# A change to a kernel

A Trainium2 kernel in raw Bass. Each change is traced through the code before it is run; then its result is given, and at the end why.

## The inputs

From the reference program:

~~~python
D_MODEL = 1024
BATCH = 1
SEQ = 512
DEPTH = 2
DEC_BATCH = 8
DEC_SEQ = 4
PAST_LEN = 1024
PAGE_SIZE = 128
M_HEADS = 4
M_HEAD_DIM = D_MODEL // 8
M_WIDTH = M_HEADS * M_HEAD_DIM
CONV_WIDTH = 4
M_CHUNK = 64
A_HEAD_DIM = 64
A_HEADS = (D_MODEL // 2) // A_HEAD_DIM
A_KV_HEADS = A_HEADS // 2
A_GROUP = A_HEADS // A_KV_HEADS
A_WIDTH = A_HEADS * A_HEAD_DIM
A_KV_WIDTH = A_KV_HEADS * A_HEAD_DIM
IDX_HEADS = 8
IDX_DIM = 64
TOPK_MAX = 256
Q_BLOCK = 128
ROPE_THETA = 10000.0
D_FF = ((8 * D_MODEL // 3 + 255) // 256) * 256
NORM_EPS = 1e-6
PROJ_SPLITS = (M_WIDTH, M_WIDTH, M_WIDTH, M_WIDTH, M_HEADS, M_HEADS,
               A_WIDTH, A_KV_WIDTH, A_KV_WIDTH, IDX_HEADS * IDX_DIM, IDX_DIM, IDX_HEADS)
D_IN = sum(PROJ_SPLITS)
MIX_WIDTH = M_WIDTH + A_WIDTH
kernel_name = "hybrid_mlstm_dsa_decoder_step"
_drawn_inputs = setup_inputs
def setup_inputs(seed: int = 0) -> dict:
    key = jax.random.key(seed)
    ks = jax.random.split(key, 24)
    n_pages = PAST_LEN // PAGE_SIZE
    n_used = DEC_BATCH * n_pages
    n_pool = n_used + n_used // 4
    def nrm(k, shape, scale=1.0):
        return scale * jax.random.normal(k, shape, jnp.float32)
    page_table = jax.random.permutation(ks[5], n_pool)[:n_used].reshape(DEC_BATCH, n_pages).astype(jnp.int32)
    b_gate = jnp.concatenate([nrm(ks[13], (DEPTH, M_HEADS), 0.1),
                              3.0 + nrm(ks[14], (DEPTH, M_HEADS), 0.5)], axis=-1)
    return {
        "x_prompt": nrm(ks[0], (BATCH, SEQ, D_MODEL)),
        "x_sample": nrm(ks[1], (DEC_BATCH, DEC_SEQ, D_MODEL)),
        "cache_k": nrm(ks[2], (DEPTH, n_pool, PAGE_SIZE, A_KV_HEADS, A_HEAD_DIM)),
        "cache_v": nrm(ks[3], (DEPTH, n_pool, PAGE_SIZE, A_KV_HEADS, A_HEAD_DIM)),
        "cache_kidx": nrm(ks[4], (DEPTH, n_pool, PAGE_SIZE, IDX_DIM)),
        "page_table": page_table,
        "state_C": nrm(ks[6], (DEPTH, DEC_BATCH, M_HEADS, M_HEAD_DIM, M_HEAD_DIM), 0.1),
        "state_n": nrm(ks[7], (DEPTH, DEC_BATCH, M_HEADS, M_HEAD_DIM), 0.1),
        "state_m": nrm(ks[8], (DEPTH, DEC_BATCH, M_HEADS)),
        "state_conv": nrm(ks[9], (DEPTH, DEC_BATCH, CONV_WIDTH - 1, 2 * M_WIDTH)),
        "g_mix": 1.0 + nrm(ks[10], (DEPTH, D_MODEL), 0.1),
        "w_in": nrm(ks[11], (DEPTH, D_MODEL, D_IN), D_MODEL ** -0.5),
        "conv_w": nrm(ks[12], (DEPTH, CONV_WIDTH, 2 * M_WIDTH), CONV_WIDTH ** -0.5),
        "b_gate": b_gate,
        "g_mout": 1.0 + nrm(ks[15], (DEPTH, M_WIDTH), 0.1),
        "g_q": 1.0 + nrm(ks[16], (DEPTH, A_HEAD_DIM), 0.1),
        "g_k": 1.0 + nrm(ks[17], (DEPTH, A_HEAD_DIM), 0.1),
        "w_out": nrm(ks[18], (DEPTH, MIX_WIDTH, D_MODEL), MIX_WIDTH ** -0.5),
        "g_ffn": 1.0 + nrm(ks[19], (DEPTH, D_MODEL), 0.1),
        "w_gate_up": nrm(ks[20], (DEPTH, D_MODEL, 2 * D_FF), D_MODEL ** -0.5),
        "w_down": nrm(ks[21], (DEPTH, D_FF, D_MODEL), D_FF ** -0.5),
    }
def setup_inputs(seed=0):
    import zlib
    import numpy as np
    out = dict(_drawn_inputs(seed))
    spreads = {}
    factors = {'g_q': 2.869}
    for name, (base, spread) in spreads.items():
        noise = np.random.default_rng([zlib.crc32(name.encode()), seed]).standard_normal(out[name].shape)
        drawn = base * np.exp(spread * noise) if base else spread * noise
        out[name] = __import__('jax').numpy.asarray(drawn.astype(out[name].dtype))
    for name, factor in factors.items():
        out[name] = (out[name] * factor).astype(out[name].dtype)
    return out
~~~

## The kernel

This version passes the check below. Parts that the changes do not touch are left out, as marked.

~~~python
from contextlib import ExitStack
import concourse.bass as bass
from concourse import mybir
F32 = mybir.dt.float32
I32 = mybir.dt.int32
ACT = mybir.ActivationFunctionType
ALU = mybir.AluOpType
AX = mybir.AxisListType
P = 128
D = 1024
KT = D // P
SEQ = 512
DB, DT = 8, 4
NS = DB * DT
T = SEQ + NS
HALF = T // 2
DEPTH = 2
PAGE = 128
PAGES = 8
PAST = PAGE * PAGES
POOL = DB * PAGES * 5 // 4
MH = 4
KVH, QH, IH, HD = 4, 8, 8, 64
# ... lines 24 to 28 left out
KEYS = PAST + NS
# ... lines 30 to 33 left out
SLABS = ([("small", 0, 80)]
# ... lines 35 to 43 left out
def slots_before(i):
    return sum(SLOTS[kind] for kind, _, _ in SLABS[:i])
STORES = 2 + DB + 1 + 2
CONST = [("ident", P), ("ones", P), ("cos", 160), ("sin", 160), ("bcm", NS), ("blk", DB), ("rep", 2 * P),
# ... lines 48 to 53 left out
def build(nc, A, O):
    ctx = ExitStack()
    with ctx:
        def sb(name, cols, rows=P, dt=F32):
            return ctx.enter_context(nc.sbuf_tensor(name, [rows, cols], dt))
        layer_semaphores = []
        def sem(name, layer=True):
            s = ctx.enter_context(nc.semaphore(name))
            if layer:
                layer_semaphores.append(s)
            return s
        s_kpage_in0 = sem("kpage_in0")
        s_kpage_in1 = sem("kpage_in1")
        s_kpage_in2 = sem("kpage_in2")
        s_kpage_in3 = sem("kpage_in3")
        s_vpage_in0 = sem("vpage_in0")
# ... lines 70 to 75 stand in the diff
        s_out_done = sem("out_done")
        s_kipage_in0 = sem("kipage_in0")
        s_kipage_in1 = sem("kipage_in1")
        s_gate_in = sem("gate_in")
        s_g_in = sem("g_in")
# ... lines 81 to 96 left out
        s_kt_turned = sem("kt_turned")
        s_s_pv = sem("s_pv")
# ... lines 99 to 152 left out
        s_s_log = sem("s_log")
        s_kt_copied = sem("kt_copied")
        s_s_neg = sem("s_neg")
        s_s_exp = sem("s_exp")
        s_s_pt = sem("s_pt")
        s_s_ptc = sem("s_ptc")
# ... lines 159 to 189 left out
        s_sample_mask = sem("sample_mask")
        s_s_logits = sem("s_logits")
        s_s_norm = sem("s_norm")
        s_mix_ready = sem("mix_ready")
        s_dve_chain = sem("dve_chain")
# ... lines 195 to 203 left out
        ring = sb("ring", 2 * 4096)
        proj = sb("proj", 13860)
        rawr = sb("rawr", 3 * 571)
        cq = sb("cq", KT * T)
        qk2 = sb("qk2", 4096)
        kiT = sb("kiT", SEQ)
        pen = sb("pen", 3 * SEQ)
        R4 = sb("R4", 4224)
        pen_s = sb("pen_s", KEYS, NS)
# ... lines 213 to 223 left out
        pages = sb("pages", DB * PAGES, 1, I32)
        psum = ctx.enter_context(nc.psum_tensor("psum", [P, 8 * 512], F32))
        def ps(bank, n=1):
            return psum[:, 512 * bank:512 * (bank + n)]
        def const(name, rows=P):
            a, n = CAT[name]
            return con[0:rows, a:a + n]
        ident, ones = const("ident"), const("ones")
        xv = x[:, :].rearrange("p (k t) -> p k t", k=KT)
        xnv = xn[:, :].rearrange("p (k t) -> p k t", k=KT)
        cqv = cq[:, :].rearrange("p (k t) -> p k t", k=KT)
        g80 = proj[:, 0:400].rearrange("p (t c) -> p t c", t=5)
        qi = proj[:, 400:3600].rearrange("p (t h d) -> p t h d", t=5, h=10)
        qk = proj[:, 3600:7440].rearrange("p (t h d) -> p t h d", t=5, h=12)
        va = proj[:, 7440:8720].rearrange("p (t c) -> p t c", t=5)
        mv = proj[:, 8720:11300].rearrange("p (t h c) -> p t h c", t=5, h=MH)
        mo = proj[:, 11300:13860].rearrange("p (t c) -> p t c", t=5)
        hid = proj[:, 0:FT * T].rearrange("p (f t) -> p f t", f=FT)
        htok = proj[:, 400:2960].rearrange("p (t h d) -> p t h d", t=5, h=MH)
        kw = xn[:, 0:2560].rearrange("p (t h d) -> p t h d", t=5, h=MH)
        raw = [rawr[:, 571 * m:571 * m + 571] if m < 3 else R4[:, 1369 + 571 * (m - 3):1369 + 571 * (m - 2)] for m in range(8)]
        qiT = qk2[:, 0:2048].rearrange("p (g t) -> p g t", g=4)
        kiTb = qk2[0:HD, 2048:4096].rearrange("p (s c) -> p s c", s=2)
        c0 = qk2[:, :].rearrange("p (b h d) -> p b h d", b=DB, h=MH)
        qT = qk2[:, 0:2048].rearrange("p (g t) -> p g t", g=4)
        kT2 = qk2[:, 2048:4096].rearrange("p (g t) -> p g t", g=4)
        penv = pen[:, :].rearrange("p (j s) -> p j s", j=3)
        gr = cq[0:MH, 0:7 * T].rearrange("p (r t) -> p r t", r=7)
        rm, ra = pen[0:MH, 0:T], pen[0:MH, T:2 * T]
        relu_p = R4[:, 0:1024].rearrange("p (s c) -> p s c", s=2)
        relu_s = R4[:, 0:2 * KEYS].rearrange("p (g c) -> p g c", g=2)
        ki_pages = R4[:, 2400:3424].rearrange("p (s g d) -> p s g d", s=2, g=PAGES)
        wx = R4[0:NS, 3500:3756]
        sd = R4[:, 0:2048].rearrange("p (s t) -> p s t", s=4)
        dtmp = R4[:, 2048:3072].rearrange("p (s t) -> p s t", s=2)
        ct = R4[:, 3072:4096].rearrange("p (s t) -> p s t", s=2)
        kmask = (R4[0:NS, 2048:3072], R4[0:NS, 1024:2048])
# ... lines 261 to 269 left out
        c_end, n_end = R4[:, 3072:3584], R4[0:1, 3584:4096]
# ... lines 271 to 274 left out
        a_score = proj[:, 400:1936].rearrange("p (s c) -> p s c", s=3)
        a_pt = proj[:, 1936:2960].rearrange("p (s c) -> p s c", s=2)
        atok = proj[:, 2960:3472]
        a_neg = small[:, 328:336]
        a_sum = small[:, 336:352].rearrange("p (s h) -> p s h", s=2)
        s_max = small[:, 352:355]
# ... lines 281 to 289 stand in the diff
        mrow = tiny[0:MH, 46:55]
# ... lines 291 to 305 stand in the diff
            kind, _, n = SLABS[i]
            base = 4096 * (i % 2)
            nk = FT if kind == "down" else KT
            cols = 512 if kind == "ffn" else n
            return ring[:, base:base + nk * cols].rearrange("p (k n) -> p k n", k=nk)
# ... lines 311 to 313 left out
        def sync_layer(block, l):
            @block.sync
            def _(sp):
# ... lines 317 to 322 left out
                sp.dma_start(R4[0:24, 3072:4096], A["state_conv"][lay, :, :, :].rearrange("a b j c -> (a b j) c")).then_inc(s_vec_in, 16)
                def load_slab(i):
                    kind, c, n = SLABS[i]
                    sem = s_slab_in_even if i % 2 == 0 else s_slab_in_odd
                    dst = slab_view(i)
                    if i >= 2:
                        sp.wait_ge(s_out_done, slots_before(i - 1))
                    if kind == "small":
                        for a, b, c in ((0, 8, MI), (8, 80, IK)):
                            sp.dma_start(dst[:, :, a:b], w_in[:, :, c:c + b - a].rearrange("a (k p) n -> p (a k) n", p=P)).then_inc(sem, 16)
                    elif kind == "ffn":
                        for a, c in ((0, c), (256, DFF + c)):
                            sp.dma_start(dst[:, :, a:a + 256], w_gu[:, :, c:c + 256].rearrange("a (k p) n -> p (a k) n", p=P)).then_inc(sem, 16)
                    else:
                        w = {"tok": w_in, "conv": w_in, "out": w_out, "down": w_down}[kind]
                        sp.dma_start(dst, w[:, :, c:c + n].rearrange("a (k p) n -> p (a k) n", p=P)).then_inc(sem, 16)
                def page(i):
                    return bass.ds(l * POOL + sp.value_load(pages[0:1, i:i + 1], min_val=0, max_val=POOL - 1), 1)
                def load_index_keys(b):
                    for g in range(PAGES):
                        src = A["cache_kidx"][page(b * PAGES + g), :, :].rearrange("a p d -> p (a d)")
# ... lines 344 to 371 left out
                sp.dma_start(O["v_p"][lay, 0, :, :, :].rearrange("a (t p) h d -> p (a t) (h d)", p=P), va[:, 0:4, :]).then_inc(s_kv_stored, 16)
                sp.dma_start(O["v_s"][lay, :, :, :, :].rearrange("a b t h d -> (a b t) (h d)"), va[0:NS, 4, :]).then_inc(s_kv_stored, 16)
# ... lines 374 to 378 left out
                sp.dma_start(O["m_s"][lay, :, :].rearrange("a b h -> h (a b)"), mrow[:, 1:9], allow_slow_non_contiguous=True).then_inc(s_kv_stored, 16)
                sp.wait_ge(s_out_done, OUT0)
                sp.dma_start(nrow, A["state_n"][lay, :, :, :].rearrange("a b h d -> (a b) (h d)")).then_inc(s_n0_in, 16)
                def load_pages(b, names):
# ... lines 383 to 389 stand in the diff
                sp.wait_ge(s_tail_copied, 1)
                sp.dma_start(O["conv_p"][lay, 0, :, :].rearrange("a j c -> (a j) c"), tail_rows[0:3, :]).then_inc(s_stored, 16)
                sp.dma_start(O["conv_s"][lay, :, :, :].rearrange("a b j c -> (a b j) c"), tail_rows[3:27, :]).then_inc(s_stored, 16)
                load_both(0)
# ... lines 394 to 403 left out
                sp.wait_ge(s_kv_stored, 16 * 8)
                sp.wait_ge(s_hn_ready, 1)
                load_both(2)
                load_both(3)
# ... lines 408 to 422 stand in the diff
        def pool_layer(block, l):
            @block.gpsimd
            def _(pool):
                pool.memset(mv[:, 0:4, :, P:P + 1], 1.0)
# ... lines 427 to 440 left out
                def mask_keys(h):
                    pool.tensor_tensor(kmask[h % 2].rearrange("p (b d) -> p b d", b=DB), kw[0:NS, 4, h, :].unsqueeze(1).broadcast_to([NS, DB, P]),
                                       const("blk", NS).unsqueeze(2).broadcast_to([NS, DB, P]), ALU.mult).then_inc(s_kmask_ready, 1)
# ... lines 444 to 460 left out
        def act_layer(block, l):
            @block.scalar
            def _(act):
                chain = [0]
                def step(ins):
                    chain[0] += 1
                    ins.then_inc(s_act_chain, 1)
                    act.wait_ge(s_act_chain, chain[0])
                def norm(squares, summed, rstd_ready, out):
# ... lines 470 to 474 left out
                    step(act.activation(out, ps(4, 2).rearrange("p (h t) -> p h t", h=2)[:, :, 0:HALF], ACT.Ln,
                                        bias=eps[:, :], scale=1.0 / D))
                    act.activation(out, out, ACT.Exp, scale=-0.5).then_inc(rstd_ready, 1)
# ... lines 478 to 480 left out
                def token_slab(n, parts):
                    for i in range(3):
                        src = slot(n + i).rearrange("p (t c) -> p t c", t=2)
                        for c, m, dst in parts:
                            if i < 2:
                                ins = act.activation(dst[:, 2 * i:2 * i + 2], like(src[:, :, c:c + m], dst, 1), ACT.Copy)
                            else:
                                ins = act.activation(dst[0:NS, 4], like(src[0:NS, 0, c:c + m], dst, 0), ACT.Copy)
                        ins.then_inc(s_out_free, 1)
                def like(src, dst, free):
                    if len(dst.shape) == 3:
                        return src
                    if free:
                        return src.rearrange("p t (h d) -> p t h d", h=dst.shape[2])
                    return src.rearrange("p (h d) -> p h d", h=dst.shape[2])
                def token_group(n, i, m, dst, func):
                    src = slot(n + i).rearrange("p (t c) -> p t c", t=2)
                    if i < 2:
                        ins = act.activation(dst[:, 2 * i:2 * i + 2], like(src[:, :, 0:m], dst, 1), func)
                    else:
                        ins = act.activation(dst[0:NS, 4], like(src[0:NS, 0, 0:m], dst, 0), func)
# ... lines 502 to 505 left out
                rstd = R4[:, 0:T].rearrange("p (h t) -> p h t", h=2)
                norm(s_sq1, s_sum1, s_rstd1, rstd)
                src = slot(0)[:, 0:400].rearrange("p (t c) -> p t c", t=5)
                act.activation(g80[:, 0:4, :], src[:, 0:4, :], ACT.Copy)
                act.activation(g80[0:NS, 4, :], src[0:NS, 4, :], ACT.Copy).then_inc(s_out_free, 1)
# ... lines 511 to 514 left out
                step(act.activation(gr[:, 2, :], gr[:, 2, :], ACT.Exp, scale=-1.0))
                act.activation(gr[:, 2, :], gr[:, 2, :], ACT.Ln, bias=1.0).then_inc(s_gate_log, 1)
                act.wait_ge(s_gate_rows_ready, 1)
                act.activation(gr[:, 4, :], gr[:, 6, :], ACT.Exp, scale=-1.0)
                act.activation(gr[:, 5, 0:SEQ], gr[:, 0, 0:SEQ], ACT.Exp, bias=negM[:, SEQ - 1:SEQ])
                act.activation(gr[:, 5, SEQ:T], gr[:, 5, SEQ:T], ACT.Exp)
                act.activation(winter, winter, ACT.Exp).then_inc(s_gate_exps, 1)
                for i in range(5):
                    act.wait_ge(s_idx_turned, i + 1)
                    act.activation(qiT[:, i, :] if i < 4 else kiT[:, :], ps(4 + i % 2), ACT.Copy).then_inc(s_idx_copied, 1)
                act.wait_ge(s_idx_turned, 6)
                act.activation(qiTs.rearrange("p b (h t) -> p h b t", h=IH),
                               ps(6)[0:HD, 0:256].rearrange("p (h b t) -> p h b t", h=IH, b=DB), ACT.Copy)
                act.activation(kiTs, ps(6)[0:HD, 256:288], ACT.Copy)
                act.activation(wS, ps(7)[:, 0:64].rearrange("p (g c) -> p g c", g=2), ACT.Copy).then_inc(s_idx_copied, 1)
                token_slab(7, [(0, 256, qk[:, :, 8:12, :]), (256, 256, va)])
                for n in range(3 * IH):
# ... lines 532 to 535 left out
                    act.activation(relu_p[:, n % 2, 0:(j + 1) * P], ps(4 + n % 2)[:, 0:(j + 1) * P], ACT.Relu,
                                   scale=HD ** -0.5).then_inc(s_relu_done, 1)
                for u in range(10):
                    if u < DB:
                        b = u
                        for hf in range(2):
                            act.wait_ge(s_kiturn, 2 * b + hf + 1)
                            if b >= 2:
                                act.wait_ge(s_sdots, 2 * (b - 2) + hf + 1)
                            act.activation(kiTb[:, b % 2, 512 * hf:512 * hf + 512], ps(6 + hf)[0:HD, :], ACT.Copy).then_inc(s_kicopy, 1)
                    if u % 5 in (1, 3, 4):
                        if u < 5:
                            token_group(10, u // 2, 512, mv[:, :, :, 0:P], ACT.Copy)
                        else:
                            token_group(13, (u - 5) // 2, 512, mo, ACT.Sigmoid)
                    if u in (3, 7):
# ... lines 552 to 554 left out
                        act.activation(relu_s[:, u // 4, 0:PAST], ps(4, 2), ACT.Relu, scale=HD ** -0.5).then_inc(s_srelu, 1)
                act.wait_ge(s_snew, 1)
                act.activation(relu_s[:, :, PAST:KEYS], ps(6)[:, 0:64].rearrange("p (g c) -> p g c", g=2), ACT.Relu,
                               scale=HD ** -0.5).then_inc(s_srelu, 1)
                act.wait_ge(s_qk_sums, 1)
                for rows, t in ((P, slice(0, 4)), (NS, slice(4, 5))):
                    step(act.activation(small_ss[0:rows, t, :], small_ss[0:rows, t, :], ACT.Ln, bias=eps[0:rows, :], scale=1.0 / HD))
                    ins = act.activation(small_ss[0:rows, t, :], small_ss[0:rows, t, :], ACT.Exp, scale=-0.5)
                ins.then_inc(s_qk_rstd, 1)
                for m in range(8):
# ... lines 565 to 570 left out
                    act.activation(r_[:, 3:3 + HALF], src[:, 0, 0:HALF], ACT.Copy)
                    act.activation(r_[:, 3 + HALF:3 + SEQ], src[:, 1, 0:SEQ - HALF], ACT.Copy)
                    act.activation(r_[:, 3 + SEQ:571].rearrange("p (b c) -> p b c", b=DB)[:, :, 3:7],
                                   src[:, 1, SEQ - HALF:HALF].rearrange("p (b c) -> p b c", b=DB), ACT.Copy).then_inc(s_out_free, 1)
# ... lines 575 to 579 left out
                act.activation(tail_rows, ps(0, 2)[0:27, :], ACT.Copy).then_inc(s_tail_copied, 1)
                for g in range(8):
# ... lines 582 to 584 left out
                    act.activation(ct[:, g % 2, :], ps(g % 2), ACT.Copy).then_inc(s_c0_copied, 1)
                act.wait_ge(s_s_dt, 1)
                act.activation(sds.rearrange("p h t -> p (h t)"), sds.rearrange("p h t -> p (h t)"), ACT.Exp).then_inc(s_s_de, 1)
                for n in range(4 * MH):
                    act.wait_ge(s_dtmp_ready, n + 1)
                    d = dtmp[:, n % 2, P * (n % 4):SEQ]
                    act.activation(d, d, ACT.Exp).then_inc(s_dexp, 1)
                act.wait_ge(s_c_sum, 1)
                act.activation(c_end, ps(2), ACT.Copy)
                act.activation(n_end, ps(3)[0:1, :], ACT.Copy).then_inc(s_c_copied, 1)
                act.wait_ge(s_hsq, 1)
                for rows, t in ((P, slice(0, 4)), (NS, slice(4, 5))):
                    step(act.activation(hss[0:rows, t, :], hss[0:rows, t, :], ACT.Ln, bias=eps[0:rows, :], scale=1.0 / P))
                    ins = act.activation(hss[0:rows, t, :], hss[0:rows, t, :], ACT.Exp, scale=-0.5)
                ins.then_inc(s_hrstd, 1)
                for h in range(MH):
# ... lines 601 to 604 left out
                    act.activation(mixv[:, h, :], ps(2 * (h % 2), 2)[:, 0:T], ACT.Copy).then_inc(s_mix_copied, 1)
                for g in range(8):
                    act.wait_ge(s_qt_turned, g + 1)
                    act.activation(qT[:, g, :] if g < 4 else kT2[:, g - 4, :], ps(4 + g % 2), ACT.Copy).then_inc(s_qt_copied, 1)
                for n in range(4 * QH + 1):
                    if n < 4 * QH:
                        j, h = n // QH, n % QH
# ... lines 612 to 615 left out
                        act.activation(a_score[:, n % 3, 0:w], a_score[:, n % 3, 0:w], ACT.Exp, bias=a_neg[:, n % 4:n % 4 + 1],
                                       scale=HD ** -0.5, accum_out=a_sum[:, j % 2, h:h + 1]).then_inc(s_a_p, 1)
                    if n >= 1:
                        m = n - 1
                        w = (m // QH + 1) * P
                        act.wait_ge(s_pt_turned, m + 1)
# ... lines 622 to 640 stand in the diff
                    if f == 0:
                        act.wait_ge(s_xn2_ready, KT)
                    if f >= 2:
                        act.wait_ge(s_up_free, f - 1)
                    act.activation(sig(f), ps(0, 2).rearrange("p (h t) -> p h t", h=2)[:, :, 0:HALF], ACT.Silu).then_inc(s_gate_silu, 1)
        def tensor_layer(block, l):
            @block.tensor
            def _(pe):
                def slot(n):
                    if n > FFN0 + 1 and n < DOWN0:
                        pe.wait_ge(s_up_free if n % 2 else s_gate_silu, (n - FFN0) // 2)
                    elif n >= DOWN0:
                        pe.wait_ge(s_out_free, n - 1 - 2 * FT)
                    elif n >= 2:
# ... lines 655 to 670 left out
                def feature_tile(i, n, c, src):
# ... lines 672 to 675 left out
                    for k in range(nk):
                        if n == FFN0:
                            pe.wait_ge(s_xn2_ready, k + 1)
                        for hf in range(2):
                            mm = pe.matmul(out[:, 512 * hf:512 * hf + HALF], w[:, k, c:c + P],
                                           src[:, k, HALF * hf:HALF * hf + HALF], start=(k == 0), stop=(k == nk - 1))
                    mm.then_inc(s_out_done, 1)
                def sum_squares(squares, k):
                    pe.wait_ge(squares, k + 1)
                    for hf in range(2):
                        mm = pe.matmul(ps(4 + hf)[:, 0:HALF], ones, cqv[:, k, HALF * hf:HALF * hf + HALF],
# ... lines 687 to 689 left out
                pe.transpose(ps(6)[:, 0:80], vec[0:80, :], ident[0:80, 0:80])
                for m in range(8):
                    mm = pe.transpose(ps(7)[:, 24 * m:24 * m + 24], R4[0:24, 3072 + P * m:3072 + P * m + P], ident[0:24, 0:24])
# ... lines 693 to 709 left out
                for q in range(2):
                    for c, r, t in [(c, r, t) for t, (c, r) in enumerate(TILES)]:
                        mm = pe.transpose(ps(4 + 2 * q, 2)[0:MH, c:c + r], g80[0:r, t, MH * q:MH * q + MH], ident[0:r, 0:r])
# ... lines 713 to 716 left out
                for g in range(5):
                    if g >= 2:
                        pe.wait_ge(s_idx_copied, g - 1)
                    for t in range(4):
                        mm = pe.transpose(ps(4 + g % 2)[:, P * t:P * t + P], qi[:, t, 2 * g:2 * g + 2, :].rearrange("p h d -> p (h d)"), ident)
                    mm.then_inc(s_idx_turned, 1)
                for h in range(IH + 1):
                    pe.transpose(ps(6)[0:HD, NS * h:NS * h + NS], qi[0:NS, 4, h, :], ident[0:NS, 0:NS])
                pe.wait_ge(s_w_spread, 1)
                for g in range(2):
                    mm = pe.transpose(ps(7)[:, NS * g:NS * g + NS], wx[:, P * g:P * g + P], ident[0:NS, 0:NS])
# ... lines 728 to 731 left out
                for t, (c, r) in enumerate(TILES):
                    for q, row in enumerate((0, 4, 5)):
                        pe.transpose(ps(6)[0:r, 12 * t + MH * q:12 * t + MH * q + MH], gr[:, row, c:c + r], ident[0:MH, 0:MH])
                pe.transpose(ps(6)[0:NS, 60:64], winter, ident[0:MH, 0:MH])
                pe.transpose(ps(6)[0:DB, 64:68], winter.rearrange("p (b t) -> p b t", b=DB)[:, :, 3], ident[0:MH, 0:MH])\
# ... lines 737 to 746 left out
                for u in range(10):
                    b = u
                    if b < DB:
                        pe.wait_ge(s_kipage_in0 if b % 2 == 0 else s_kipage_in1, 16 * PAGES * (b // 2 + 1))
                        for hf in range(2):
                            if b >= 1:
                                pe.wait_ge(s_kicopy, 2 * (b - 1) + hf + 1)
# ... lines 754 to 757 left out
                    if b < DB:
                        r0 = NS * (b % 4)
                        if b == 4:
                            pe.wait_ge(s_srelu, 1)
                        for hf in range(2):
                            pe.wait_ge(s_kicopy, 2 * b + hf + 1)
                            pe.matmul(ps(4 + hf)[r0:r0 + NS, :], qiTs[:, b, :], kiTb[:, b % 2, 512 * hf:512 * hf + 512],
                                      start=True, stop=True).then_inc(s_sdots, 1)
                    if b == DB:
                        for b in range(DB):
                            r0 = NS * (b % 4)
# ... lines 769 to 831 left out
                for h in range(MH):
# ... lines 833 to 835 left out
                    for hf in range(2):
                        mm = pe.matmul(ps(2 * (h % 2) + hf), mv[0:NS, 4, h, 0:P], kmask[h % 2][:, 512 * hf:512 * hf + 512], start=True, stop=True)
                    mm.then_inc(s_u_sum, 1)
                pe.matmul(ps(5)[0:DB, :], const("blk", NS), kw[0:NS, 4, :, :].rearrange("p h d -> p (h d)"), start=True, stop=True)\
# ... lines 840 to 842 left out
                def mem_score(n):
                    h, s = n // 4, n % 4
                    if s == 0:
                        if h >= 2:
                            pe.wait_ge(s_dtmp_ready, 4 * (h - 1))
                        pe.matmul(ps(h % 2), const("sel", MH)[:, P * h:P * h + P], negM[:, 0:SEQ], start=True, stop=True).then_inc(s_negm_bc, 1)
# ... lines 849 to 874 left out
                for h in range(MH):
                    if h >= 2:
                        pe.wait_ge(s_mix_copied, h - 1)
                    for t, (c, r) in enumerate(TILES):
                        mm = pe.transpose(ps(2 * (h % 2), 2)[:, c:c + r], htok[0:r, t, h, :], ident[0:r, 0:r])
                    mm.then_inc(s_mix_turned, 1)
                pe.wait_ge(s_num_read, MH)
                for g in range(8):
# ... lines 883 to 886 left out
                    for t in range(4):
                        src = qk[:, t, 2 * g:2 * g + 2, :] if g < 4 else k_twice[:, t, g - 4, :, :]
                        mm = pe.transpose(ps(4 + g % 2)[:, P * t:P * t + P], src.rearrange("p h d -> p (h d)"), ident)
                    mm.then_inc(s_qt_turned, 1)
                for i in range(4):
                    pe.transpose(ps(6)[:, NS * i:NS * i + NS], qk[0:NS, 4, 2 * i:2 * i + 2, :].rearrange("p h d -> p (h d)"), ident[0:NS, 0:NS])
                for p in range(2):
                    mm = pe.transpose(ps(7)[:, NS * p:NS * p + NS], qk[0:NS, 4, 8 + 2 * p:10 + 2 * p, :].rearrange("p h d -> p (h d)"), ident[0:NS, 0:NS])
# ... lines 895 to 898 left out
                def turn_out(j):
# ... lines 900 to 902 left out
                    for f in range(4):
                        mm = pe.transpose(ps(6)[:, P * f:P * f + P], atok[:, P * f:P * f + P], ident)
                    mm.then_inc(s_a_turned, 1)
                for n in range(4 * QH + 2):
                    if n < 4 * QH:
                        j, h = n // QH, n % QH
# ... lines 909 to 913 left out
                    if 1 <= n <= 4 * QH:
# ... lines 915 to 918 left out
                        for s in range(m // QH + 1):
                            mm = pe.transpose(ps(2 + m % 2)[:, P * s:P * s + P], a_score[:, m % 3, P * s:P * s + P], ident)
                        mm.then_inc(s_pt_turned, 1)
                    if n >= 2:
                        m = n - 2
                        j, h = m // QH, m % QH
# ... lines 925 to 927 left out
                        for s in range(j + 1):
                            mm = pe.matmul(ps(4 + j % 2)[:, HD * h:HD * h + HD], a_pt[:, m % 2, P * s:P * s + P],
                                           va[:, s, HD * (h // 2):HD * (h // 2) + HD], start=(s == 0), stop=(s == j))
                        mm.then_inc(s_pv, 1)
# ... lines 932 to 982 stand in the diff
                    if m >= 2:
                        sum_squares(s_sq2, m - 2)
                sum_squares(s_sq2, KT - 2)
                sum_squares(s_sq2, KT - 1).then_inc(s_sum2, 1)
# ... lines 987 to 992 left out
        def vector_layer(block, l):
            @block.vector
            def _(dve):
                chain = [0]
                def step(ins):
                    chain[0] += 1
                    ins.then_inc(s_dve_chain, 1)
                    dve.wait_ge(s_dve_chain, chain[0])
# ... lines 1001 to 1011 left out
                rstd = R4[:, 0:T]
# ... lines 1013 to 1019 left out
                dve.tensor_tensor(wx.rearrange("p (b h t) -> p b h t", b=DB, h=IH),
                                  const("rep", NS).rearrange("p (b h t) -> p b h t", b=DB, h=IH),
                                  g80[0:NS, 4, 72:80].unsqueeze(1).unsqueeze(3).broadcast_to([NS, DB, IH, DT]),
                                  ALU.mult).then_inc(s_w_spread, 1)
                def rope(buf, h0, nh, tmp):
                    for tiles, r in ((slice(0, 4), P), (slice(4, 5), NS)):
                        nt = 4 if r == P else 1
                        a = buf[0:r, tiles, h0:h0 + nh, 0:32]
                        b = buf[0:r, tiles, h0:h0 + nh, 32:64]
                        cos, sin = (const(n, r).rearrange("p (t d) -> p t d", t=5)[:, tiles, :].unsqueeze(2).broadcast_to([r, nt, nh, 32])
# ... lines 1030 to 1039 left out
                rope(qi, 0, 9, R4)
# ... lines 1041 to 1110 left out
                dve.tensor_copy(pen_s[:, 0:PAST], ps(4, 2)[0:NS, :])
                dve.tensor_tensor(pen_s[:, PAST:KEYS], ps(7)[0:NS, 0:NS], const("newpen", NS), ALU.add).then_inc(s_sscore_copied, 1)
                dve.wait_ge(s_sscore_copied, 1)
                def pick_sample(rounds):
                    for _ in range(rounds):
                        step(dve.max(m8[0:NS, :], pen_s[:, :]))
                        step(dve.match_replace(pen_s[:, :], m8[0:NS, :], pen_s[:, :], GONE))
                for m in range(8):
# ... lines 1119 to 1136 left out
                    if m < 7:
                        pick_sample(1)
                def columns(t, rows, q):
                    return acol[0:rows, t, q, :]
                for t, (_, r) in enumerate(TILES):
# ... lines 1142 to 1155 left out
                dve.tensor_tensor(sds, sds, const("bcm", NS).unsqueeze(1).broadcast_to([NS, MH, NS]), ALU.mult).then_inc(s_s_sd, 1)
                wi = gcols[0:NS, 60:64]
                nqm = R4[0:NS, 0:NS].rearrange("p (h b) -> p h b", h=MH)
                step(dve.tensor_tensor(nqm, ps(7)[0:NS, 0:NS].rearrange("p (h b) -> p h b", h=MH),
                                       const("blk", NS).unsqueeze(1).broadcast_to([NS, MH, DB]), ALU.mult))
                step(dve.tensor_reduce(den[0:NS, 4, :], nqm, AX.X, ALU.add))
# ... lines 1162 to 1196 left out
                for n in range(4 * MH):
                    h, s = n // 4, n % 4
                    if n + 1 < 4 * MH:
                        decays(n + 1)
                    dve.wait_ge(s_dexp, n + 1)
                    dve.wait_ge(s_mem_s, n + 1)
                    if s == 0 and h >= 1:
                        dve.wait_ge(s_num, h)
# ... lines 1205 to 1212 stand in the diff
                step(dve.tensor_scalar(neg, d, -1.0, None, ALU.mult))
                step(dve.tensor_tensor(d, d, neg, ALU.max))
                step(dve.tensor_tensor(d, d, columns(4, NS, 1), ALU.max))
                step(dve.reciprocal(d, d))
                step(dve.tensor_tensor(htok[0:NS, 4, :, :], htok[0:NS, 4, :, :], d.unsqueeze(2).broadcast_to([NS, MH, P]), ALU.mult))
                for t, (_, r) in enumerate(TILES):
                    s = R4[0:r, 0:512].rearrange("p (h d) -> p h d", h=MH)
                    step(dve.tensor_tensor(s, htok[0:r, t, :, :], htok[0:r, t, :, :], ALU.mult))
                    ins = dve.tensor_reduce(hss[0:r, t, :], s, AX.X, ALU.add)
# ... lines 1222 to 1228 left out
                for t, (_, r) in enumerate(TILES):
# ... lines 1230 to 1240 left out
                for h in range(QH):
                    r0, src, p = HD * (h // 2 % 2), HD * (h % 2), h // 4
                    dve.tensor_copy(s_q[r0:r0 + HD, p, :, DT * h:DT * h + DT],
                                    ps(6)[src:src + HD, NS * (h // 2):NS * (h // 2) + NS].rearrange("p (b t) -> p b t", b=DB))
                dve.tensor_copy(kTnew.rearrange("p g s -> p (g s)"), ps(7)[:, 0:2 * NS]).then_inc(s_s_q_ready, 1)
# ... lines 1246 to 1249 left out
                for n in range(4 * QH + 1):
                    if n < 4 * QH:
                        j, h = n // QH, n % QH
                        w = (j + 1) * P
                        dve.wait_ge(s_a_s, n + 1)
                        if n >= 3:
                            dve.wait_ge(s_pt_turned, n - 2)
                        mask = const("pen0") if j == 0 else penv[:, j - 1, 0:w]
                        step(dve.tensor_tensor_reduce(a_score[:, n % 3, 0:w], ps(n % 2)[:, 0:w], mask, 1.0, GONE, ALU.add, ALU.max,
# ... lines 1259 to 1267 stand in the diff
                        dve.wait_ge(s_pv, QH * (j + 1))
                        dve.wait_ge(s_a_p, QH * (j + 1))
                        step(dve.reciprocal(a_sum[:, j % 2, :], a_sum[:, j % 2, :]))
                        if j >= 1:
                            dve.wait_ge(s_a_turned, j)
                        dve.tensor_tensor(atok.rearrange("p (h d) -> p h d", h=QH), ps(4 + j % 2).rearrange("p (h d) -> p h d", h=QH),
                                          a_sum[:, j % 2, :].unsqueeze(2).broadcast_to([P, QH, HD]), ALU.mult).then_inc(s_a_tok, 1)
                        if j >= 1:
                            copy_out(j - 1)
# ... lines 1277 to 1283 stand in the diff
                    dve.tensor_scalar(s_prob, s_prob, s_max[:, 1:2], None, ALU.mult).then_inc(s_s_norm, 1)
                dve.wait_ge(s_s_pv, DB)
                for h in range(QH):
                    p, src, dst = h // 4, HD * (h // 2 % 2), HD * (h % 2)
                    ins = dve.tensor_copy(seqs(mixv[dst:dst + HD, 4 + h // 2, :]),
# ... lines 1289 to 1298 left out
                apply_norm(R4[:, 0:T], 40, s_xn2_ready)
# ... lines 1300 to 1308 left out
        xtok = proj[:, 0:5 * D].rearrange("p (t d) -> p t d", t=5)
        with nc.Block() as block:
            @block.sync
            def _(sp):
# ... lines 1313 to 1317 left out
            def _(pe):
                pe.wait_ge(s_const_in, 16)
                pe.wait_ge(s_x_in, 48)
                for k in range(KT):
                    if k >= 4:
                        pe.wait_ge(s_x_copied, k - 3)
                    for t, (c, r) in enumerate(TILES):
                        mm = pe.transpose(ps(2 * (k % 4), 2)[:, c:c + r], xtok[0:r, t, P * k:P * k + P], ident[0:r, 0:r])
                    mm.then_inc(s_x_turned, 1)
            @block.vector
            def _(dve):
# ... lines 1329 to 1344 left out
        with nc.Block() as block:
            @block.tensor
            def _(pe):
                for t, (c, r) in enumerate(TILES):
                    if t >= 4:
                        pe.wait_ge(s_y_copied, t - 3)
                    for k in range(KT):
                        mm = pe.transpose(ps(2 * (t % 4), 2)[0:r, P * k:P * k + P], xv[:, k, c:c + r], ident)
                    mm.then_inc(s_y_turned, 1)
            @block.vector
            def _(dve):
# ... lines 1356 to 1359 left out
            def _(sp):
                for t, (c, r) in enumerate(TILES):
                    sp.wait_ge(s_y_copied, t + 1)
                    dst = O["y_p"][0, c:c + r, :] if t < 4 else O["y_s"][:, :, :].rearrange("b t d -> (b t) d")
                    sp.dma_start(dst, xtok[0:r, t, :]).then_inc(s_y_stored, 16)
# ... lines 1365 to 1370 left out
_INS = ["x_prompt", "x_sample", "cache_k", "cache_v", "cache_kidx", "page_table", "state_C", "state_n", "state_m", "state_conv",
# ... lines 1372 to 1401 left out
def kernel(**inputs):
# ... lines 1403 to 1415 left out
    for n, shape in _OUTS:
        O[n] = nc.dram_tensor(f"out_{n}_dram", shape, F32, kind="ExternalOutput").ap()
# ... lines 1418 to 1420 left out
~~~

## The check

Each version is built for the chip and then run in the instruction-level simulator with its race detector on. The run must end, and the outputs must be finite and agree with the reference within bounds. A version can fail by a data race, a semaphore race, a deadlock, NaN or inf, wrong values, a read of memory that it has not written, or a refusal by the build. The simulator fills memory that was never written with NaN and refuses most reads of bytes that still belong to an earlier tile. The race detector takes semaphore waits and drains, with what follows from them, as order. Queue order serves between TensorE's matmuls and transposes, except in the row-tile case below; on another engine it does not order a compute instruction's write after an earlier compute instruction's read, whatever the distance. It also counts as data races, when nothing orders them, two engines on one PSUM bank and 32-partition quadrant, reads included; two matmuls from different row tiles of one tiling mode into one bank and quadrant; and two Pool instructions in which different Q7 cores both read or both write the same 16 partitions, the cores being counted from each operand's start partition. A wait on an engine's compute instruction covers its earlier compute instructions. Most reads of SBUF or PSUM bytes last written under another tensor's name are refused, padding included.

## Change 1, to the kernel above

~~~diff
--- before.py
+++ after.py
@@ -70,6 +70,10 @@
         s_vpage_in1 = sem("vpage_in1")
         s_vpage_in2 = sem("vpage_in2")
         s_vpage_in3 = sem("vpage_in3")
+        s_vpage_in4 = sem("vpage_in4")
+        s_vpage_in5 = sem("vpage_in5")
+        s_vpage_in6 = sem("vpage_in6")
+        s_vpage_in7 = sem("vpage_in7")
         s_slab_in_even = sem("slab_in_even")
         s_slab_in_odd = sem("slab_in_odd")
         s_vec_in = sem("vec_in")
@@ -281,9 +285,10 @@
         s_q = kiT[:, :].rearrange("p (g b c) -> p g b c", g=2, b=DB)
         kTnew = small[:, 0:64].rearrange("p (g s) -> p g s", g=2)
         k_twice = proj[:, 11300:13348].rearrange("p (t h i d) -> p t h i d", t=4, h=KVH, i=2)
-        kTb = proj[:, 8720:10768].rearrange("p (g s) -> p g s", g=2)
+        kTb = [proj[:, c:c + 2048].rearrange("p (g s) -> p g s", g=2) for c in (8720, 400)]
         s_prob = proj[:, 10768:11824]
-        s_pt = proj[:, 11824:12976].rearrange("p (g c) -> p g c", g=9)
+        s_pt = [proj[:, c:c + 1152].rearrange("p (g c) -> p g c", g=9) for c in (11824, 2448)]
+        s_logit = (psum[:, 0:KEYS], psum[:, 3 * 512 - NS:3 * 512 - NS + KEYS])
         small_ss = rawr[:, 1024:1084].rearrange("p (t h) -> p t h", t=5)
         m0T = tiny[0:MH, 0:8]
         bgate = tiny[0:MH, 8:10]
@@ -291,15 +296,18 @@
         winter = tiny[0:MH, 10:42]
         decT = tiny[0:8, 42:46]
         acol = gcols[:, 0:60].rearrange("p (t q h) -> p t q h", t=5, q=3)
-        def page_buffer(early, late, b):
-            buf = early if b % 4 < 2 else late
-            return buf[:, 2048 * (b % 2):2048 * (b % 2) + 2048].rearrange("p (g c) -> p g c", g=PAGES)
+        def logit_parts(g, turned):
+            c = NS * g
+            return ((s_logit[g][:, c:c + 512], turned[:, :, 0:512]), (s_logit[g][:, c + 512:c + PAST], turned[:, :, 512:PAST]),
+                    (s_logit[g][:, PAST * (1 - g):PAST * (1 - g) + NS], kTnew))
+        K_PLACE = [b for buf in (ring[:, 0:4096], cq, qk2, ring[:, 0:4096]) for b in (buf, buf)]
+        V_PLACE = [b for buf in (ring[:, 4096:8192], R4, cq, qk2) for b in (buf, buf)]
         def k_pages(b):
-            return page_buffer(ring[:, 0:4096], cq, b)
+            return K_PLACE[b][:, 2048 * (b % 2):2048 * (b % 2) + 2048].rearrange("p (g c) -> p g c", g=PAGES)
         def v_pages(b):
-            return page_buffer(ring[:, 4096:8192], R4, b)
+            return V_PLACE[b][:, 2048 * (b % 2):2048 * (b % 2) + 2048].rearrange("p (g c) -> p g c", g=PAGES)
         k_in = (s_kpage_in0, s_kpage_in1, s_kpage_in2, s_kpage_in3)
-        v_in = (s_vpage_in0, s_vpage_in1, s_vpage_in2, s_vpage_in3)
+        v_in = (s_vpage_in0, s_vpage_in1, s_vpage_in2, s_vpage_in3, s_vpage_in4, s_vpage_in5, s_vpage_in6, s_vpage_in7)
         def sig(f):
             return R4[:, T * (1 + f % 2):T * (1 + f % 2) + T].rearrange("p (h t) -> p h t", h=2)
         def slab_view(i):
@@ -383,7 +391,7 @@
                     for g in range(PAGES):
                         at = page(b * PAGES + g)
                         for name in names:
-                            buf, sem = (k_pages(b), k_in[b % 4]) if name == "cache_k" else (v_pages(b), v_in[b % 4])
+                            buf, sem = (k_pages(b), k_in[b % 4]) if name == "cache_k" else (v_pages(b), v_in[b])
                             sp.dma_start(buf[:, g, :], A[name][at, :, :].rearrange("a p d -> p (a d)")).then_inc(sem, 16)
                 def load_both(b):
                     load_pages(b, ("cache_k", "cache_v"))
@@ -408,15 +416,13 @@
                 for b in range(4, DB):
                     sp.wait_ge(s_kt_turned, 4 * (b - 3))
                     load_pages(b, ("cache_k",))
-                for b in (4, 5):
-                    sp.wait_ge(s_s_pv, b - 3)
+                for b in range(4, DB):
+                    if b == 6:
+                        sp.wait_ge(s_kt_turned, 4 * 6)
                     load_pages(b, ("cache_v",))
-                sp.wait_ge(s_kt_turned, 4 * 6)
+                sp.wait_ge(s_kt_turned, 4 * DB)
                 load_slab(8)
-                for b in (6, 7):
-                    sp.wait_ge(s_s_pv, b - 3)
-                    load_pages(b, ("cache_v",))
-                sp.wait_ge(s_s_pv, 6)
+                sp.wait_ge(s_s_pv, 2)
                 load_slab(9)
                 for i in range(10, len(SLABS)):
                     load_slab(i)
@@ -622,19 +628,25 @@
                         if m >= 2:
                             act.wait_ge(s_pv, m - 1)
                         act.activation(a_pt[:, m % 2, 0:w], ps(2 + m % 2)[:, 0:w], ACT.Copy).then_inc(s_pt_copied, 1)
-                for g in range(2):
-                    for b in range(4 * g, 4 * g + 4):
-                        for i in range(4):
-                            act.wait_ge(s_kt_turned, 4 * b + i + 1)
-                            if b >= 1 and i == 0:
-                                act.wait_ge(s_s_log, b)
-                            act.activation(kTb[:, i // 2, 512 * (i % 2):512 * (i % 2) + 512], ps(3 + i), ACT.Copy).then_inc(s_kt_copied, 1)
+                def copy_keys(b):
+                    for i in range(4):
+                        act.wait_ge(s_kt_turned, 4 * b + i + 1)
+                        if b >= 2 and i == 0:
+                            act.wait_ge(s_s_log, b - 1)
+                        act.activation(kTb[b % 2][:, i // 2, 512 * (i % 2):512 * (i % 2) + 512], ps(5 + i % 2), ACT.Copy).then_inc(s_kt_copied, 1)
+                def sample_probs(g):
                     act.wait_ge(s_s_neg, g + 1)
-                    act.activation(s_prob, ps(0, 3)[:, 0:KEYS], ACT.Exp, bias=s_max[:, 0:1], scale=HD ** -0.5,
+                    act.activation(s_prob, s_logit[g], ACT.Exp, bias=s_max[:, 0:1], scale=HD ** -0.5,
                                    accum_out=s_max[:, 1:2]).then_inc(s_s_exp, 1)
                     act.wait_ge(s_s_pt, g + 1)
-                    act.activation(s_pt[:, 0:8, :].rearrange("p g c -> p (g c)"), ps(3, 2), ACT.Copy)
-                    act.activation(s_pt[0:NS, 8, :], ps(5)[0:NS, 0:P], ACT.Copy).then_inc(s_s_ptc, 1)
+                    act.activation(s_pt[g][:, 0:8, :].rearrange("p g c -> p (g c)"), ps(5, 2), ACT.Copy)
+                    act.activation(s_pt[g][0:NS, 8, :], ps(2)[0:NS, P:2 * P], ACT.Copy).then_inc(s_s_ptc, 1)
+                for b in range(6):
+                    copy_keys(b)
+                sample_probs(0)
+                copy_keys(6)
+                copy_keys(7)
+                sample_probs(1)
                 norm(s_sq2, s_sum2, s_rstd2, rstd)
                 for f in range(FT):
                     act.wait_ge(s_out_done, FFN0 + 2 * f + 1)
@@ -932,51 +944,71 @@
                         if h == 4 and j >= 1:
                             turn_out(j - 1)
                 turn_out(3)
+                def turn_keys(b):
+                    pe.wait_ge(k_in[b % 4], 16 * PAGES * (b // 4 + 1))
+                    if b == 6:
+                        pe.wait_ge(s_s_ptc, 1)
+                    for i in range(4):
+                        if 4 * b + i >= 2:
+                            pe.wait_ge(s_kt_copied, 4 * b + i - 1)
+                        for q in range(4):
+                            pg = 4 * (i % 2) + q
+                            mm = pe.transpose(ps(5 + i % 2)[:, P * q:P * q + P], k_pages(b)[:, pg, P * (i // 2):P * (i // 2) + P], ident)
+                        mm.then_inc(s_kt_turned, 1)
+                def sample_logits(b):
+                    pe.wait_ge(s_kt_copied, 4 * b + 4)
+                    g, r0 = b // 4, NS * (b % 4)
+                    for dst, keys in logit_parts(g, kTb[b % 2])[0:2]:
+                        for p in range(2):
+                            mm = pe.matmul(dst[r0:r0 + NS, :], s_q[:, p, b, :], keys[:, p, :], start=(p == 0), stop=False,
+                                           skip_group_check=True)
+                    mm.then_inc(s_s_log, 1)
+                def finish_logits(g):
+                    new = logit_parts(g, kTb[0])[2][0]
+                    for b in range(4 * g, 4 * g + 4):
+                        for p in range(2):
+                            pe.matmul(new[NS * (b % 4):NS * (b % 4) + NS, :], s_q[:, p, b, :], kTnew[:, p, :], start=(p == 0), stop=False,
+                                      skip_group_check=True)
+                    pe.wait_ge(s_sample_mask, 1)
+                    for (dst, _), (c, w) in zip(logit_parts(g, kTb[0]), ((0, 512), (512, 512), (PAST, NS))):
+                        mm = pe.matmul(dst, const("rep", NS)[:, P * g:P * g + P], pen_s[:, c:c + w], start=False, stop=True,
+                                       skip_group_check=True)
+                    mm.then_inc(s_s_logits, 1)
+                def turn_probs(g):
+                    pe.wait_ge(s_s_norm, g + 1)
+                    pe.wait_ge(s_kt_copied, 24 if g == 0 else 32)
+                    for i in range(8):
+                        pe.transpose(ps(5, 2)[:, P * i:P * i + P], s_prob[:, NS * g + P * i:NS * g + P * i + P], ident)
+                    new = PAST * (1 - g)
+                    pe.transpose(ps(2)[0:NS, P:2 * P], s_prob[:, new:new + NS], ident).then_inc(s_s_pt, 1)
+                def sample_values(b):
+                    g, r0 = b // 4, NS * (b % 4)
+                    pe.wait_ge(s_s_ptc, g + 1)
+                    pe.wait_ge(v_in[b], 16 * PAGES)
+                    for p in range(2):
+                        out = ps(7)[:, NS * (2 * b + p):NS * (2 * b + p) + NS]
+                        for pg in range(PAGES):
+                            pe.matmul(out, v_pages(b)[:, pg, P * p:P * p + P], s_pt[g][:, pg, r0:r0 + NS], start=(pg == 0), stop=False)
+                        mm = pe.matmul(out, va[0:NS, 4, P * p:P * p + P], s_pt[g][0:NS, 8, r0:r0 + NS], start=False, stop=True)
+                    mm.then_inc(s_s_pv, 1)
                 pe.wait_ge(s_a_copied, 4)
-                for g in range(2):
-                    if g == 1:
-                        pe.wait_ge(s_s_exp, 1)
-                    for b in range(4 * g, 4 * g + 4):
-                        r0 = NS * (b % 4)
-                        pe.wait_ge(k_in[b % 4], 16 * PAGES * (b // 4 + 1))
-                        for i in range(4):
-                            if b >= 1:
-                                pe.wait_ge(s_kt_copied, 4 * (b - 1) + i + 1)
-                            if b == 4 and i == 0:
-                                pe.wait_ge(s_s_ptc, 1)
-                            for q in range(4):
-                                pg = 4 * (i % 2) + q
-                                mm = pe.transpose(ps(3 + i)[:, P * q:P * q + P], k_pages(b)[:, pg, P * (i // 2):P * (i // 2) + P], ident)
-                            mm.then_inc(s_kt_turned, 1)
-                        pe.wait_ge(s_kt_copied, 4 * b + 4)
-                        for hf in range(3):
-                            w = 512 if hf < 2 else NS
-                            for p in range(2):
-                                rhs = kTb[:, p, 512 * hf:512 * hf + 512] if hf < 2 else kTnew[:, p, :]
-                                mm = pe.matmul(ps(hf)[r0:r0 + NS, 0:w], s_q[:, p, b, :], rhs, start=(p == 0), stop=False,
-                                               skip_group_check=True)
-                        mm.then_inc(s_s_log, 1)
-                    pe.wait_ge(s_sample_mask, 1)
-                    for hf in range(3):
-                        w = 512 if hf < 2 else NS
-                        mm = pe.matmul(ps(hf)[:, 0:w], const("rep", NS)[:, P * g:P * g + P], pen_s[:, 512 * hf:512 * hf + w],
-                                       start=False, stop=True, skip_group_check=True)
-                    mm.then_inc(s_s_logits, 1)
-                    pe.wait_ge(s_s_norm, g + 1)
-                    for i in range(9):
-                        w = P if i < 8 else NS
-                        mm = pe.transpose(ps(3, 3)[0:w, P * i:P * i + P], s_prob[:, P * i:P * i + w], ident)
-                    mm.then_inc(s_s_pt, 1)
-                    pe.wait_ge(s_s_ptc, g + 1)
-                    for b in range(4 * g, 4 * g + 4):
-                        r0 = NS * (b % 4)
-                        pe.wait_ge(v_in[b % 4], 16 * PAGES * (b // 4 + 1))
-                        for p in range(2):
-                            out = ps(7)[:, NS * (2 * b + p):NS * (2 * b + p) + NS]
-                            for pg in range(PAGES):
-                                pe.matmul(out, v_pages(b)[:, pg, P * p:P * p + P], s_pt[:, pg, r0:r0 + NS], start=(pg == 0), stop=False)
-                            mm = pe.matmul(out, va[0:NS, 4, P * p:P * p + P], s_pt[0:NS, 8, r0:r0 + NS], start=False, stop=True)
-                        mm.then_inc(s_s_pv, 1)
+                turn_keys(0)
+                for b in range(5):
+                    turn_keys(b + 1)
+                    sample_logits(b)
+                    if b == 3:
+                        finish_logits(0)
+                turn_probs(0)
+                sample_logits(5)
+                turn_keys(6)
+                turn_keys(7)
+                sample_logits(6)
+                sample_logits(7)
+                finish_logits(1)
+                for b in range(DB):
+                    if b == 4:
+                        turn_probs(1)
+                    sample_values(b)
                 pe.wait_ge(s_mix_ready, 1)
                 for m in range(8):
                     feature_tile(8 + m // 4, OUT0 + m, P * (m % 4), mixv)
@@ -1205,8 +1237,6 @@
                     dve.tensor_tensor(sd[:, s, P * s:SEQ], dtmp[:, n % 2, P * s:SEQ], ps(2 + n % 2)[:, 0:SEQ - P * s], ALU.mult).then_inc(s_sd, 1)
                     if s == 1 and h >= 1:
                         values(h - 1)
-                    else:
-                        pick_sample(1)
                 values(MH - 1)
                 d = den[0:NS, 4, :]
                 neg = small[0:NS, 356:360]
@@ -1259,9 +1289,9 @@
                                                       a_neg[:, 4 + n % 4:5 + n % 4]))
                         dve.tensor_scalar(a_neg[:, n % 4:n % 4 + 1], a_neg[:, 4 + n % 4:5 + n % 4], -HD ** -0.5, None, ALU.mult)\
                            .then_inc(s_a_max, 1)
-                    if n < 12:
+                    if 7 <= n < 4 * QH:
                         pick_sample(1)
-                    elif n == 12:
+                    elif n == 4 * QH:
                         dve.tensor_scalar(pen_s[:, :], pen_s[:, :], GONE / 2, NEG, ALU.is_gt, ALU.mult).then_inc(s_sample_mask, 1)
                     if n >= QH and n % QH == 2 or n == 4 * QH:
                         j = n // QH - 1
@@ -1277,7 +1307,7 @@
                 copy_out(3)
                 for g in range(2):
                     dve.wait_ge(s_s_logits, g + 1)
-                    step(dve.tensor_reduce(s_max[:, 2:3], ps(0, 3)[:, 0:KEYS], AX.X, ALU.max))
+                    step(dve.tensor_reduce(s_max[:, 2:3], s_logit[g], AX.X, ALU.max))
                     dve.tensor_scalar(s_max[:, 0:1], s_max[:, 2:3], -HD ** -0.5, None, ALU.mult).then_inc(s_s_neg, 1)
                     dve.wait_ge(s_s_exp, g + 1)
                     step(dve.reciprocal(s_max[:, 1:2], s_max[:, 1:2]))
~~~

### Trace

1. Hunks in order.
 - Four semaphores, `s_vpage_in4..7`.
 - `kTb` and `s_pt` become pairs inside `proj`. `s_logit` names two PSUM ranges.
 - `logit_parts`, `K_PLACE` and `V_PLACE` are new. K and V pages use ring, cq, qk2 and R4. `v_in` has eight entries.
 - SP: `v_in[b]`, new waits before V 6, slab 8 and slab 9; the `s_s_pv` waits before V 4..7 go.
 - ACT: `copy_keys` and `sample_probs` copy from banks 5, 6 and 2, and the Exp reads `s_logit[g]`.
 - PE: the sample attention is split into functions and pipelined.
 - DVE: `pick_sample(1)` leaves the memory loop, and the prompt attention loop runs it for 7 <= n < 32. The mask moves to n == 32. The reduce reads `s_logit[g]`.

2. PSUM shapes. KEYS = 1024 + 32 = 1056. `s_logit[0]` is columns 0..1055: banks 0 and 1, and bank 2 columns 0..31. `s_logit[1]` is 1504..2559: bank 2 columns 480..511, then banks 3 and 4. In `logit_parts(1)`, c = 32 gives 1536..2047 and 2048..2559, one bank each, and `PAST * (1 - g)` = 0 gives the new keys at 1504..1535. No matmul output crosses a bank.

3. Do the probabilities follow the changed order? For g = 1, `s_prob` holds the new keys at 0..31 and the past at 32..1055. `turn_probs(1)` reads `NS * g + P * i` = 32 + 128i, and `new` = 0. For g = 0 these are 128i and 1024. Block 8 goes to `ps(2)[0:NS, P:2 * P]`, columns 128..255, and ACT copies exactly those. Values land in matching blocks.

4. Accumulation bits. In banks 0, 1, 3 and 4 each b has its own quadrant; p = 0 clears and p = 1 adds, so the mask matmul with start=False finds the bits set. In bank 2, `finish_logits(g)` opens each quadrant just before its mask, with no transpose between. Clearing from group 1 or from the transposes meets only finished data. PSUM page semantics (the Trainium skill, PSUM) make this sound: bits are cleared, not data, per bank and quadrant. Bank 7 groups are still sequential.

5. Keys by hand. Tile index 4b+i writes bank 5 + i%2 and waits `s_kt_copied` >= index - 1, which means the copy two tiles back is done. Index 2 waits 1; index 21 waits 20; index 31 waits 30. ACT copies into `kTb[b % 2]` after `s_s_log` >= b - 1: b = 2 waits 1 (`sample_logits(0)`), b = 7 waits 6 (`sample_logits(5)`). Each is the last reader of that buffer.

6. Can the pipeline lock? PE issues keys 0, 1, logits 0, keys 2, logits 1, up to keys 5, logits 4. Before keys 5 it has issued logits 3, so `copy_keys(5)` gets its 4. `turn_probs(0)` waits norm 1 and copied 24. ACT reaches `sample_probs(0)` after copy 24, and DVE supplies neg and norm. Then `s_s_pt` = 1, `s_s_ptc` = 1. Logits 5 makes `s_s_log` 6, keys 6 and 7 follow, and ACT's copies of them need 5 and 6. `finish_logits(1)` leads to neg 2, exp 2, norm 2; values 0..3 need only ptc 1 and V 0..3. No cycle.

7. Bank collisions. DVE and ACT read banks 0..2 for group 0 while PE writes 3, 4, 5, 6. PE next writes bank 2 after `s_s_norm` 1, which follows exp. `finish_logits(1)` writes bank 2 after `turn_keys(6)` waited `s_s_ptc` 1. The group 1 reads of banks 2..4 run beside writes to bank 7 only. `turn_probs(1)` waits norm 2 and copied 32 before banks 5, 6 and 2. Entry is covered by `pe.wait_ge(s_a_copied, 4)`, after DVE's last reads of banks 4..6.

8. Overlap in `proj`. `kTb[1]` is 400..2447, over `a_score` and part of `a_pt`; `s_pt[1]` is 2448..3599, over `a_pt` and `atok`, stopping at `qk`'s 3600. The first ACT write there waits `s_kt_turned` 5, behind all prompt attention on PE, and `s_a_copied` 4 puts DVE's work before it. `s_prob` is single: exp 2 follows ACT's wait for `s_s_pt` 1, PE's last read.

9. Page buffers on SP.
 - K4 into qk2 waits turned 4, after PE's last read of `qT` and `kT2`. K6 and K7 into ring low wait 12 and 16; K0 and K1 were read by 8.
 - V4 and V5 into cq follow turned 16, when K2 and K3 are read.
 - V6 and V7 into qk2 wait 24, the end of K4 and K5.
 - Slab 8 waits 32, after K6 and K7. Slab 9 waits `s_s_pv` 2, after V0 and V1.
 - PE needs V6 and V7 only after these waits can pass. Each `v_in[b]` receives 8 × 16 = `16 * PAGES`. `k_in` is reused only after PE passed its first wait. The later squares in cq follow the out projection, which sits behind all values on PE.

10. Selection count. Before: 7 in the m loop, 13 of 16 in the memory loop, 12 in attention, 32 in total. Now 7 + 25 = 32, and 32 × 8 = 256. The mask at n == 32 comes after the last stepped `match_replace`, and PE waits `s_sample_mask` before reading `pen_s`. DVE waits on nothing from the sample stage before it.

11. What did the removed picks order? In the memory loop the multiply at n reads `dtmp[:, n % 2]`; the next trip calls `decays(n + 2)`, which refills that half. The old `step` calls drained DVE between them, and `values` stood there in the other trips. Does a printed wait replace them? `s_mem_s` n + 1 and `s_dexp` n + 1 precede the multiply, so neither covers it. The body of `decays` is in omitted lines 1162 to 1196; a wait on `s_sd` there would close it. The printed code neither proves nor excludes one, so this stays a risk and not a finding.

12. Attention trips n < 7 without picks: `a_neg[:, 4 + n % 4]` is rewritten four trips later, after later `step` waits that cover the earlier read. `s_max` columns are rewritten for g = 1 only after exp 1 and norm. The placement of `m8` is omitted; its picks already ran beside both `a_sum` halves at n = 8..11.

13. Operands: ACT and DVE read contiguous fp32 PSUM, PE writes only PSUM, and all new buffers are views of existing tensors, so no space grows. Weighing: no printed line yields a fault. The riskiest new access in the diff is `finish_logits(1)` into bank 2, closed by `pe.wait_ge(s_s_ptc, 1)`. The remaining doubt is a DVE write after read on `dtmp`, which would be a data race. The forecast is a pass.

Verdict before the run: it passes the check (chance of passing: 70 in 100).

### Result

The version passed the check.

## Why change 1 passed

A near version failed with a data race:

~~~text
PsumBankConflict: PSUM bank conflict (core 0): PE WRITE(psum) and the earlier DVE READ(psum) both use PSUM bank 2, partitions 0-31, and nothing orders them: the earlier instruction is DVE instruction #621 and engine PE is only synchronized with DVE instructions through #620.
Prior Instruction I-8196 : DVE TensorReduce wait:S[s_logits]>=1 out=[dt.float32@small_set+354:[[400, 128], [1, 1]]] in=[dt.float32@psum_set:[[4096, 128], [1, 1056]]] op=AluOpType.max axis=AxisListType.X  update:S[dve_chain]++1
[cut]
~~~

From that version to this one:

~~~diff
--- before.py
+++ after.py
@@ -959,10 +959,15 @@
                     pe.wait_ge(s_kt_copied, 4 * b + 4)
                     g, r0 = b // 4, NS * (b % 4)
-                    for dst, keys in logit_parts(g, kTb[b % 2]):
+                    for dst, keys in logit_parts(g, kTb[b % 2])[0:2]:
                         for p in range(2):
                             mm = pe.matmul(dst[r0:r0 + NS, :], s_q[:, p, b, :], keys[:, p, :], start=(p == 0), stop=False,
                                            skip_group_check=True)
                     mm.then_inc(s_s_log, 1)
-                def add_mask(g):
+                def finish_logits(g):
+                    new = logit_parts(g, kTb[0])[2][0]
+                    for b in range(4 * g, 4 * g + 4):
+                        for p in range(2):
+                            pe.matmul(new[NS * (b % 4):NS * (b % 4) + NS, :], s_q[:, p, b, :], kTnew[:, p, :], start=(p == 0), stop=False,
+                                      skip_group_check=True)
                     pe.wait_ge(s_sample_mask, 1)
                     for (dst, _), (c, w) in zip(logit_parts(g, kTb[0]), ((0, 512), (512, 512), (PAST, NS))):
@@ -993,5 +998,5 @@
                     sample_logits(b)
                     if b == 3:
-                        add_mask(0)
+                        finish_logits(0)
                 turn_probs(0)
                 sample_logits(5)
@@ -1000,5 +1005,5 @@
                 sample_logits(6)
                 sample_logits(7)
-                add_mask(1)
+                finish_logits(1)
                 for b in range(DB):
                     if b == 4:
~~~

The weak point is bank 2, which both groups share: `s_logit[0]` ends in its columns 0..31 and `s_logit[1]` begins at its column 480. Different columns give no protection, because the checker counts one bank and one 32-partition quadrant, reads included. The Trainium skill's PSUM page says the same of the chip.

In the near version `sample_logits` looped over all of `logit_parts(g, kTb[b % 2])`, new keys included. In the `b == 4` trip, after `add_mask(0)` and `turn_keys(5)`, it therefore wrote columns 480..511 of bank 2 on partitions 0-31. Nothing made PE wait for the group 0 reduce. The message names that reader, I-8196, DVE `TensorReduce` over 1056 columns after `s_logits>=1`; it is instruction #621, and PE was synchronized only through #620. The PE instruction is cut from the message, but the new-key matmuls of `sample_logits(4)` are the only PE writes to bank 2 between `add_mask(0)` and the wait on `s_s_norm` in `turn_probs(0)`; bank and quadrant fit.

Here `[0:2]` keeps `sample_logits` for group 1 in banks 3 and 4. The new-key matmuls stand in `finish_logits(1)`, issued after `turn_probs(0)` waited `s_s_norm` 1 (the reduce and the exp done) and after `turn_keys(6)` waited `s_s_ptc` 1 (ACT's copy from bank 2 done).

The trace in hindsight. The forecast was right. Step 7 decided it: it follows bank 2 from the group 0 reads through `s_s_norm` 1 and `s_s_ptc` 1 to `finish_logits(1)`, which now holds the group 1 new-key matmuls; the near version failed because it issued those of `b == 4` earlier, in `sample_logits(4)`. Steps 11 and 12 rest on left-out lines: the body of `decays` and the place of `m8`. Step 11 left open a DVE write after read on `dtmp` once the picks were gone; the pass, with the race detector on, settles that for the simulator, though the line that orders it remains unseen.

To carry over. When two pipelined groups' PSUM ranges meet inside one bank, check that each write by the later group in the shared quadrants waits for the earlier group's last read there, however far apart the columns lie.
